# A change to a kernel

A Trainium2 kernel in raw Bass. Each change is traced through the code before it is run; then its result is given, and at the end why.

## The inputs

From the reference program:

~~~python
D_MODEL = 2048
BATCH = 1
SEQ = 256
DEPTH = 1
HEAD_DIM = 128
N_HEADS_DSA = 8
N_HEADS_MOBA = 8
KV_LATENT = 256
IDX_HEADS = 16
IDX_DIM = 64
DSA_TOPK_MAX = 256
MOBA_BLOCK = 256
MOBA_TOPK_MAX = 3
N_MEM = 256
N_HEADS_MEM = 4
D_FF = -(-8 * D_MODEL // (3 * 256)) * 256
ATTN_Q_BLOCK = 128
MOBA_Q_BLOCK = 64
DSA_WIDTH = N_HEADS_DSA * HEAD_DIM
MOBA_WIDTH = N_HEADS_MOBA * HEAD_DIM
MEM_WIDTH = N_HEADS_MEM * HEAD_DIM
SPLIT_SIZES = (DSA_WIDTH, KV_LATENT, IDX_HEADS * IDX_DIM, IDX_DIM, IDX_HEADS,
               MOBA_WIDTH, MOBA_WIDTH, MOBA_WIDTH, D_MODEL, D_MODEL)
IN_WIDTH = sum(SPLIT_SIZES)
ALPHA = (2.0 * DEPTH) ** 0.25
BETA = (8.0 * DEPTH) ** -0.25
LN_EPS = 1e-5
D_MIX = D_MODEL
D_FOURIER = D_MIX // 2
N_FOURIER_GROUPS = 4
FOURIER_GROUP = D_FOURIER // N_FOURIER_GROUPS
D_MLSTM = D_MIX - D_FOURIER
N_MLSTM_HEADS = 4
HEAD_V = D_MLSTM // N_MLSTM_HEADS
HEAD_QK = HEAD_V // 2
D_QK = N_MLSTM_HEADS * HEAD_QK
N_GATES = 4 * N_MLSTM_HEADS
CHUNK = 64
def setup_inputs(seed=0):
    out = dict(first_inputs(seed))
    for name, value in second_inputs(seed + 1).items():
        if name != "x":
            out[name + "_2"] = value
    return out
def setup_inputs(seed=0):
    import zlib
    import numpy as np
    out = dict(_drawn_inputs(seed))
    spreads = {}
    factors = {'b_gate': 8.0,
     'kv_norm_g': 8.0,
     'idx_k_norm_g': 8.0,
     'idx_k_norm_b': 8.0,
     'norm1_w_2': 8.0,
     'mlstm_norm_w_2': 28.144,
     'norm2_w_2': 8.0,
     'b_conv_2': 8.0,
     'norm_f_w_2': 7.681}
    for name, (base, spread) in spreads.items():
        noise = np.random.default_rng([zlib.crc32(name.encode()), seed]).standard_normal(out[name].shape)
        drawn = base * np.exp(spread * noise) if base else spread * noise
        out[name] = __import__('jax').numpy.asarray(drawn.astype(out[name].dtype))
    for name, factor in factors.items():
        out[name] = (out[name] * factor).astype(out[name].dtype)
    return out
~~~

## The kernel

This version passes the check below. Parts that the changes do not touch are left out, as marked.

~~~python
from contextlib import ExitStack
import numpy as np
import concourse.bass as bass
from concourse import mybir
F32 = mybir.dt.float32
F32R = mybir.dt.float32r
BF16 = mybir.dt.bfloat16
I32 = mybir.dt.int32
ALU = mybir.AluOpType
ACT = mybir.ActivationFunctionType
AX_X = mybir.AxisListType.X
P = 128
S = 256
T = S // P
D = 2048
KT = D // P
HD = 128
# ... lines 18 to 24 left out
FT = FF // P
# ... lines 26 to 39 left out
def block_of(x, n, kt):
    first = S * kt + skew(n, kt)
    return x[:, first:first + S]
def blocks_of(x, n, b):
    first, step = 2 * b * S + skew(n, 2 * b), S + skew(n, 2 * b + 1) - skew(n, 2 * b)
    return x[:, first:first + 2 * step].rearrange("p (k t) -> p k t", k=2)[:, :, 0:S]
TILES = [("latent", 3), ("q_idx", 8), ("v_moba", 8), ("w_uk", 1), ("w_uv", 1),
         ("qk", 24), ("gate_a", 16), ("gates", 32), ("out1", 16), ("k_mem", 4), ("q_mem", 4), ("v_mem", 4), ("o_mem", 4), ("up1", 8 * FC), ("down1", FT),
# ... lines 48 to 52 left out
WIDE = [("out1", 16), ("o_mem", 4), ("down1", FT), ("out2", 16), ("down2", FT)]
# ... lines 54 to 64 left out
COL, NCOL = starts(COLS)
# ... lines 66 to 72 left out
    def mark(self, ins):
        ins.then_inc(self.sem, 1)
        self.n += 1
    def wait(self):
        self.eng.wait_ge(self.sem, at(self.n, self.i, self.per))
# ... lines 78 to 84 left out
def two_blocks(nc, x, xt, memt, stream, w_ada, cols, ln_cols, rows, ln_g, ln_b, norm_f, c_row, gate_bias, dft, out, max_store, gate_store):
    with ExitStack() as ctx:
# ... lines 87 to 100 left out
        xhi = sb("xhi", [P, KT * S + 112 // 4], F32R)
# ... lines 102 to 147 left out
        more_hi = {name: sb(f"more_hi_{name}", [P, 4, 1024], F32R, at - SHIFT) for name, at in
                   (("o_mem", at_pool), ("down1", at_pool2 + 16384), ("out2", at_pool2 + 1024), ("down2", at_pool2))}
# ... lines 150 to 181 left out
        gates_in_rows = [gate_row, sb("gate_row2", [P, D], F32, at_pool2 + 20480)]
        xn = sb("xn", [P, T, D], F32, at_pool)
        modulated = sb("modulated", [P, 2, 512], F32, at_pool + 16384)
# ... lines 185 to 212 left out
        ps = ctx.enter_context(nc.psum_tensor("ps", [P, 8, 512], F32))
# ... lines 214 to 241 left out
        def cut(n):
            return slice(512 * n, 512 * n + 512)
# ... lines 244 to 246 left out
        lo_ready = sem("lo_ready")
# ... lines 248 to 262 left out
        xT_done = sem("xT_done")
        xhi_ready = sem("xhi_ready")
        xlo_ready = sem("xlo_ready")
        shi_ready = sem("shi_ready")
        slo_ready = sem("slo_ready")
# ... lines 268 to 272 left out
        bank_done = sem("bank_done")
# ... lines 274 to 353 left out
        act_out_ready = sem("act_out_ready")
        out_landed = sem("out_landed")
        act_order = sem("act_order")
        dve_order = sem("dve_order")
        def through(g, half=2):
            return 2 * g + half
        def pair(c):
            return ps[:, 2 * (c % 2):2 * (c % 2) + 2, :].rearrange("p b n -> p (b n)")
        def reads(c):
            return c // 2 + 1
        def bank_of(h):
            return (2 * (CH["fourier"] + h // 2) + h % 2) % 4
        block = ctx.enter_context(nc.Block())
        @block.sync
        def _(sp):
            sp.dma_start(xT[:, 0:4], xt[:, 0:4]).then_inc(xT_landed[0], 16)
            sp.dma_start(raw[0][:, D // 2:D], stream[0, :, D // 2:D]).then_inc(raw_landed[0], 16)
            for s in range(1, 4):
                sp.dma_start(xT[:, 4 * s:4 * s + 4], xt[:, 4 * s:4 * s + 4]).then_inc(xT_landed[s], 16)
                sp.dma_start(raw[s][:], stream[s]).then_inc(raw_landed[s], 16)
            with sp.Fori(0, G // 4 - 1) as i:
                for s in range(4):
                    sp.wait_ge(lo_ready, at(2 * s + 2, i, 8))
                    sp.dma_start(raw[s][:], stream[at(s + 4, i, 4)]).then_inc(raw_landed[s], 16)
            for g in range(G // 4 * 4, G):
                sp.wait_ge(lo_ready, 2 * (g - 4) + 2)
                sp.dma_start(raw[g % 4][:], stream[g]).then_inc(raw_landed[g % 4], 16)
            def write(t, k):
                sp.dma_start(out[t * P:(t + 1) * P, cut(k)], xn[:, t, cut(k)]).then_inc(out_landed, 16)
            for k in range(4):
                sp.wait_ge(out_ready, k + 1)
                write(0, k)
# ... lines 386 to 393 stand in the diff
            pool.memset(ident[:], 0.0).then_inc(built, 1)
            pool.memset(ones[:], 1.0).then_inc(built, 1)
            pool.memset(zeros[:], 0.0).then_inc(built, 1)
            pool.memset(expo[:], -0.5).then_inc(built, 1)
            pool.memset(causal[:], 0.0).then_inc(built, 1)
            pool.wait_ge(built, 5)
            pool.affine_select(out=ident[:], in_=ident[:], compare_op=ALU.not_equal, fill=1.0, base=0,
                               pattern=[[-1, P]], channel_multiplier=1).then_inc(built, 1)
            for q0, c0, c1 in ((0, 0, 128), (128, 128, 384)):
                pool.affine_select(out=causal[:, c0:c1], in_=causal[:, c0:c1], compare_op=ALU.is_ge, fill=OUT_OF_SIGHT,
                                   base=q0, pattern=[[-1, c1 - c0]], channel_multiplier=1).then_inc(built, 1)
                pool.iota(iota_i[:, c0:c1], pattern=[[1, c1 - c0]], base=-q0, channel_multiplier=-1).then_inc(built, 1)
            pool.wait_ge(built, 10)
            pool.tensor_copy(dist[:], iota_i[:]).then_inc(built, 1)
            def power(n, w):
                pool.wait_ge(var_ready, n + 1)
                pool.tensor_tensor(rstd(n, 0, w), var(n, 0, w), expo[:, 0:w], ALU.pow).then_inc(rstd_ready, 1)
            power(0, 2)
            power(1, 2)
            pool.wait_ge(sig_ready, 4)
            for n in range(2):
                pool.dma_start(ada[n][:], w_ada[n]).then_inc(ada_landed[n], 16)
            def ada_turns(n0, turns, per):
                with pool.Fori(0, turns) as i:
                    for s in range(per):
                        pool.wait_ge(ada_used, at(n0 + s - 1, i, per))
# ... lines 420 to 428 left out
            for t in range(T):
                for k in range(4):
                    ada_turns(first + 2 + 2 * (up_turns + 4 * t + k), 1, 2)
                    pool.tensor_tensor(res[:, t, cut(k)], res[:, t, cut(k)], gamma_mem[:, cut(k)], ALU.mult).then_inc(mem_scaled, 1)
                    pool.wait_ge(mem_scaled, 4 * t + k + 1)
                    pool.tensor_tensor(res[:, t, cut(k)], res[:, t, cut(k)], beta_mem[:, cut(k)], ALU.add).then_inc(mem_rows_ready, 1)
# ... lines 435 to 447 left out
            def gate_rows(n):
                pool.dma_start(gates_in_rows[n][:], gate_store[n:n + 1].partition_broadcast(P)).then_inc(gate_landed[n], 16)
# ... lines 450 to 467 left out
        def _(act):
            order = Order(act, act_order)
            act.dma_start(raw[0][:, 0:D // 2], stream[0, :, 0:D // 2]).then_inc(first_half_landed, 16)
            act.dma_start(col[:], cols).then_inc(consts_landed, 16)
            act.dma_start(row[:], rows.partition_broadcast(P)).then_inc(consts_landed, 16)
            def params_in_place():
                act.wait_ge(consts_landed, 32)
            def upper(g, i=None, per=0, halves=(0, 1), slot_of=None):
                if g >= G:
                    return
                for half in halves:
                    h = 2 * g + half
                    if g == 0 and half == 0:
                        act.wait_ge(first_half_landed, 16)
                    elif g == 0 or half == 0:
                        act.wait_ge(raw_landed[g % 4], at(16 * (g // 4 + 1), i, 4 * per))
                    if slot_of is not None:
                        act.wait_ge(weights_used, 2 * slot_of + half + 1)
                    elif h >= 4:
                        act.wait_ge(weights_used, at(h - 3, i, 2 * per))
                    act.activation(whi[:, h % 4], raw[g % 4][:, 1024 * half:1024 * half + 1024], ACT.Copy)\
                       .then_inc(hi_ready, 1)
            def x_first_upper(b):
                if b % 2 == 0:
                    act.wait_ge(xT_landed[b // 2], 16)
                act.activation(blocks_of(xhi, 1, b), xT[:, 2 * b:2 * b + 2], ACT.Copy).then_inc(xhi_ready, 1)
            def x_upper(n, b0=0, b1=8, bank=0):
                for b in range(b0, b1):
                    act.wait_ge(xT_done, 8 * (n - 2) + b + 1)
# ... lines 497 to 506 stand in the diff
                                                  bias=shift[:, k:k + 1], scale=scale[:, k:k + 1]))
                    order.wait()
                else:
                    act.wait_ge(odd_modulated, 4 * (n - 3) + b // 2 + 1)
                act.activation(blocks_of(xhi, n, b), modulated[:, b % 2].rearrange("p (k t) -> p k t", k=2), ACT.Copy)\
                   .then_inc(xhi_ready, 1)
            def edge_square(e, t, k):
                act.wait_ge(added, 8 * e + 4 * t + k + 1)
                if e < 2 and k == 0:
                    act.wait_ge(shift_ready, 2 * e + t + 1)
                act.activation(ps[:, 4 * t + k], res[:, t, cut(k)], ACT.Square, bias=shift_of(t) if e < 2 else 0.0,
                               accum_out=square_sums(t, k, 1)).then_inc(edge_sq, 1)
            def edge_squares(e, t, k0=0, k1=4):
                for k in range(k0, k1):
                    edge_square(e, t, k)
            def normed_squares(t):
                for k in range(4):
                    act.wait_ge(normed[t], k + 1)
                    act.activation(ps[:, 4 * t + k], res[:, t, cut(k)], ACT.Square, accum_out=square_sums(t, k, 1))\
                       .then_inc(edge_sq, 1)
            def centred_rows():
                act.wait_ge(offset_ready, 1)
                for k in range(4):
                    act.activation(res[:, 0, cut(k)], res[:, 0, cut(k)], ACT.Identity, bias=offset_of(0), scale=scale_of(0))\
                       .then_inc(chunk_ready[0], 1)
            def scaled_rows(count):
                act.wait_ge(scale_ready, count)
                for k in range(4):
                    act.activation(xn[:, 0, cut(k)], res[:, 0, cut(k)], ACT.Copy, scale=scale_of(0)).then_inc(chunk_ready[0], 1)
            def root(t, count):
                act.wait_ge(edge_var, count)
                act.activation(root_of(t), spread(t), ACT.Sqrt).then_inc(edge_root, 1)
# ... lines 539 to 547 stand in the diff
                upper(g, halves=(1,))
                upper(g + 1)
                for b in range(2, 8):
                    x_upper_scaled(n, b, scale, shift)
                    upper(g + (b + 2) // 2, halves=(b % 2,))
            def read_out(c, g, dst, func=ACT.Copy, half=2, i=None, per=0):
                act.wait_ge(weights_used, at(through(g, half), i, 2 * per))
                if i is not None:
                    params_in_place()
                act.activation(dst, pair(c), func).then_inc(pair_read[c % 2], 1)
            def read_out_rows(c, g, dst, func=ACT.Copy, half=2):
                act.wait_ge(weights_used, through(g, half))
                act.activation(dst, ps[:, 2 * (c % 2):2 * (c % 2) + 2, :], func).then_inc(pair_read[c % 2], 1)
            def tiles4(tensor, k0):
                return tensor[:, k0:k0 + 4].rearrange("p k t -> p (k t)")
            g0 = AT["latent"]
            for b in range(2):
                x_first_upper(b)
            upper(g0)
            for b in range(2, 4):
                x_first_upper(b)
            upper(g0 + 1)
            for b in range(4, 8):
                x_first_upper(b)
            upper(g0 + 2)
            upper(g0 + 3)
            act.wait_ge(pair_read[CH["latent"] % 2], reads(CH["latent"]))
# ... lines 575 to 591 left out
            for n in range(8):
                g = AT["v_moba"] + n
                upper(g + 1)
                for h in (2 * n, 2 * n + 1):
# ... lines 596 to 598 left out
                    act.activation(idx_r[:, h % 2], ps[:, 4 + h % 4], ACT.Relu, scale=IDX_DIM ** -0.5).then_inc(idx_relu, 1)
# ... lines 600 to 618 left out
            with act.Fori(0, 2) as i:
                for q in range(4):
# ... lines 621 to 626 left out
                    for j in range(2):
                        for t, (k0, k1) in enumerate(((0, 128), (128, 384))):
                            act.wait_ge(att_max, at(4 * q + 2 * j + t + 1, i, 16))
                            act.activation(att_e[:, j, k0:k1], att_s[:, j, k0:k1], ACT.Exp, bias=misc(8 + 2 * j + t),
# ... lines 631 to 640 left out
            def gate(n, src, c, i):
# ... lines 642 to 644 left out
                for m in range(4):
                    ins = act.activation(sig[:, n, S * m:S * m + S], src(m), ACT.Sigmoid,
                                         bias=col[:, bass.ds(at(COL["b_gate"] + KT * n + u + m, i, 8), 1)])
# ... lines 648 to 697 left out
            def squares(src, counts, centred, rows=(0, 1), dst=None):
                for t in rows:
                    act.wait_ge(mean_ready if centred else res_ready, counts[t])
                    bias = misc(2 + t) if centred else 0.0
                    act.activation(ps[:, 4 * t:4 * t + 4].rearrange("p b n -> p (b n)") if dst is None else dst[:], src[:, t],
                                   ACT.Square, bias=bias, accum_out=misc(4 + t)).then_inc(sq_ready, 1)
# ... lines 704 to 744 left out
            for h in range(HEADS_MEM):
                act.wait_ge(m_max, h + 1)
                for t in range(T):
                    act.activation(mem_p[:, h, S * t:S * t + S], ps[:, 4 + h, S * t:S * t + S], ACT.Exp, bias=misc(8 + 2 * h + t),
                                   scale=HD ** -0.5, accum_out=misc(24 + 2 * h + t)).then_inc(m_exp, 1)
# ... lines 750 to 758 left out
            wide_start("o_mem")
# ... lines 760 to 764 left out
            more_upper("o_mem", 1)
            more_upper("o_mem", 2)
            upper_of_last("o_mem")
            g0, c0 = AT["up1"], CH["up1"]
            edge_squares(0, 0)
# ... lines 770 to 800 left out
            edge_squares(1, 0)
            root(0, 3)
            upper_of_next(g0)
            edge_squares(1, 1, 0, 1)
            normed_squares(0)
            root(0, 4)
            edge_squares(1, 1, 1, 4)
# ... lines 808 to 816 left out
            for g in range(g0, g0 + 4):
                upper(g + 1)
                if g == g0 + 1:
                    act.wait_ge(g_abs, 1)
                    act.activation(g_e[:], g_e[:], ACT.Exp, scale=-1.0).then_inc(g_exp, 1)
# ... lines 822 to 837 left out
            act.activation(g_m[:], g_m[:], ACT.Exp, scale=-1.0).then_inc(g_floor, 1)
# ... lines 839 to 844 left out
            for n in range(4):
# ... lines 846 to 854 left out
                act.activation(le[:], lx[:], ACT.Exp, scale=-1.0).then_inc(l_e, 1)
# ... lines 856 to 885 left out
            edge_squares(2, 0)
# ... lines 887 to 892 left out
            def middle_tap(q, i):
# ... lines 894 to 897 left out
                for m in range(4):
                    tap = at(COL["w_conv"] + 2 * FT + FT * q + m, i, 4)
                    bias = at(COL["b_conv"] + FT * q + m, i, 4)
                    ins = act.activation(conv[:, q, S * m:S * m + S], pair(c0 + q)[:, S * m:S * m + S], ACT.Identity,
                                         bias=col[:, bass.ds(bias, 1)], scale=col[:, bass.ds(tap, 1)])
# ... lines 903 to 911 left out
                    if s == 2:
                        silu_of_first(i)
            for s in range(4):
                upper(AT["down2"] - 4 + s + 1)
                if s == 0:
                    middle_tap(0, FC - 1)
                if s == 2:
                    silu_of_first(FC - 1)
            act.wait_ge(conv_done, FC)
            first_turn(hid, dhi)
            middle_tap(1, FC - 1)
            g0 = AT["down2"]
            upper(g0 + 1)
            wide_start("down2")
            act.dma_start(gamma[:], norm_f.partition_broadcast(P)).then_inc(ln_landed, 16)
            for s in range(1, 4):
                upper(g0 + s + 1)
            later_turns("down2", hid, 1, FC - 2, dhi)
            act.wait_ge(conv_done, FC + 1)
            sqrt_table()
            last_turn("down2", hid, FC - 1, dhi)
            edge_squares(3, 0)
            root(0, 9)
            edge_squares(3, 1)
            root(1, 10)
            act.wait_ge(weighted, 4)
# ... lines 938 to 943 stand in the diff
            def rest(g, i=None, per=0, halves=(0, 1)):
                if g >= G:
                    return
                for half in halves:
                    h = 2 * g + half
                    dve.wait_ge(hi_ready, at(h + 1, i, 2 * per))
                    dve.tensor_tensor(wlo[:, h % 4], raw[g % 4][:, 1024 * half:1024 * half + 1024], whi[:, h % 4].bitcast(F32),
                                      ALU.subtract).then_inc(lo_ready, 1)
            def x_first_rest(b):
                dve.wait_ge(xhi_ready, b + 1)
                dve.tensor_tensor(blocks_of(xlo, 1, b), xT[:, 2 * b:2 * b + 2], blocks_of(xhi, 1, b).bitcast(F32), ALU.subtract)\
                   .then_inc(xlo_ready, 1)
            def x_rest(n, b0, b1, bank):
                for b in range(b0, b1):
                    dve.wait_ge(xhi_ready, 8 * (n - 1) + b + 1)
                    dve.tensor_tensor(blocks_of(xlo, n, b), ps[:, bank + b].rearrange("p (k t) -> p k t", k=2),
                                      blocks_of(xhi, n, b).bitcast(F32), ALU.subtract)\
                       .then_inc(xlo_ready, 1)
            def x_odd_scaled(n, b, scale, shift):
                dve.wait_ge(xT_done, 8 * (n - 2) + b + 1)
                if b >= 2:
                    dve.wait_ge(xlo_ready, 8 * (n - 1) + b - 1)
                for f in range(2):
                    k = 2 * b + f
                    ins = dve.tensor_scalar(modulated[:, 1, S * f:S * f + S], ps[:, 4 + b % 4, S * f:S * f + S],
                                            scale[:, k:k + 1], shift[:, k:k + 1], ALU.mult, ALU.add)
                ins.then_inc(odd_modulated, 1)
            def x_rest_scaled(n, b):
                dve.wait_ge(xhi_ready, 8 * (n - 1) + b + 1)
# ... lines 973 to 980 stand in the diff
                for b in range(2, 8):
                    if b % 2 == 1:
                        x_odd_scaled(n, b, scale, shift)
                    x_rest_scaled(n, b)
                    rest(g + (b + 1) // 2, halves=((b + 1) % 2,))
                rest(g + 4, halves=(1,))
            def modulation(n, i=None, per=0):
                slot = n % 2
                dve.wait_ge(ada_landed[slot], at(16 * (n // 2 + 1), i, 8 * per))
                dve.scalar_tensor_tensor(out=ada[slot][:], in0=ada[slot][:], scalar=1.0, in1=cb[:], op0=ALU.mult, op1=ALU.mult,
                                         accum_out=mod[:, bass.ds(at(n, i, per), 1)]).then_inc(ada_used, 1)
            g0, wide_n = AT["latent"], LATENT + IDX_DIM + IDX_HEADS
            for b in range(2):
                x_first_rest(b)
            rest(g0)
            for b in range(2, 4):
                x_first_rest(b)
            rest(g0 + 1)
            for b in range(4, 8):
                x_first_rest(b)
            rest(g0 + 2)
            rest(g0 + 3)
            dve.wait_ge(weights_used, through(g0 + 2))
            dve.wait_ge(built, 11)
            order.mark(dve.tensor_copy(kw[:], ps[:, 0:2, LATENT:wide_n]))
            dve.tensor_copy(ckv[:], ps[:, 0:2, 0:LATENT]).then_inc(pair_read[0], 1)
# ... lines 1007 to 1068 left out
            def best_rounds(n):
                for _ in range(n):
                    order.wait()
                    for t, (work, _, _) in enumerate(seen):
                        order.mark(dve.max(best8[:, t], work))
                    order.wait()
                    for t, (work, _, _) in enumerate(seen):
# ... lines 1076 to 1100 left out
            with dve.Fori(0, 2) as i:
                order.enter(i, 24)
                for q in range(4):
                    g = g0 + 2 * q
                    for j, mask in enumerate((chosen, causal)):
# ... lines 1106 to 1109 left out
                    for j in range(2):
# ... lines 1111 to 1115 left out
                        for t, (k0, k1) in enumerate(((0, 128), (128, 384))):
                            dve.tensor_reduce(misc(8 + 2 * j + t), att_s[:, j, k0:k1], AX_X, ALU.max, negate=True)\
                               .then_inc(att_max, 1)
                    for j in range(2):
# ... lines 1120 to 1122 left out
                        for t, (k0, k1) in enumerate(((0, 128), (128, 384))):
# ... lines 1124 to 1134 left out
            def first_turn(name, src, hi=shi, lo=slo):
                for s in range(4):
                    dve.wait_ge(shi_ready, SRC[name] + s + 1)
                    dve.tensor_tensor(lo[:, s], src[:, s], hi[:, s].bitcast(F32), ALU.subtract).then_inc(slo_ready, 1)
# ... lines 1139 to 1143 left out
            def later_turns(name, src, n0, turns, ada0=None, hi=shi, lo=slo):
                g0, k0 = AT[name] + 4 * n0, SRC[name] + 4 * n0
                def turn(i):
                    for s in range(4):
                        dve.wait_ge(shi_ready, at(k0 + s + 1, i, 4))
                        dve.tensor_tensor(lo[:, s], src[:, at(4 * n0 + s, i, 4)], hi[:, s].bitcast(F32), ALU.subtract)\
                           .then_inc(slo_ready, 1)
# ... lines 1151 to 1158 left out
            def more_rest(name, s):
                g = AT[name] + SIZE[name] - 4 + s
                for half in range(2):
                    b = 2 * (s - 1) + half
                    dve.wait_ge(hi_ready, 2 * g + half + 1)
                    dve.tensor_tensor(more_lo[:, b], raw[g % 4][:, 1024 * half:1024 * half + 1024], more_hi[name][:, b].bitcast(F32),
                                      ALU.subtract).then_inc(lo_ready, 1)
            def last_turn(name, src, n0, hi=shi, lo=slo):
                for s in range(4):
                    dve.wait_ge(shi_ready, SRC[name] + 4 * n0 + s + 1)
                    dve.tensor_tensor(lo[:, s], src[:, 4 * n0 + s], hi[:, s].bitcast(F32), ALU.subtract).then_inc(slo_ready, 1)
# ... lines 1170 to 1214 left out
            def bank_ready(e, t, k, g):
                if (t, k) == (1, 3):
                    dve.wait_ge(weights_used, through(g))
                else:
                    dve.wait_ge(bank_done, 7 * e + 4 * t + k + 1)
            def add_bank(e, t, k, g):
                bank_ready(e, t, k, g)
                dve.scalar_tensor_tensor(out=res[:, t, cut(k)], in0=res[:, t, cut(k)], scalar=ALPHA, in1=ps[:, 4 * t + k],
                                         op0=ALU.mult, op1=ALU.add, accum_out=sums(t, k, 1)).then_inc(added, 1)
                if k == 0:
                    dve.wait_ge(added, 8 * e + 4 * t + 1)
                    dve.tensor_scalar(shift_of(t), sums(t, 0, 1), -4.0 / D, None, ALU.mult).then_inc(shift_ready, 1)
                if k == 2:
                    dve.wait_ge(added, 8 * e + 4 * t + 3)
                    order.mark(dve.tensor_reduce(scratch(t), sums(t, 0, 3), AX_X, ALU.add))
            def add_banks(e, t, g):
                for k in range(4):
                    add_bank(e, t, k, g)
# ... lines 1233 to 1275 left out
            def gated(e, t, k, g, gate_row):
                bank_ready(e, t, k, g)
                dve.tensor_tensor(xn[:, t, cut(k)], ps[:, 4 * t + k], gate_row[:, cut(k)], ALU.mult).then_inc(gated_ready, 1)
            def add_gated(e, t, k):
                dve.wait_ge(gated_ready, 8 * (e - 2) + 4 * t + k + 1)
                dve.tensor_tensor(res[:, t, cut(k)], res[:, t, cut(k)], xn[:, t, cut(k)], ALU.add).then_inc(added, 1)
# ... lines 1282 to 1287 left out
            def second_gated(e, k, g, gate_row):
                gated(e, 1, k, g, gate_row)
                add_gated(e, 1, k)
# ... lines 1291 to 1323 left out
                dve.tensor_scalar(misc(8 + 2 * h, 2), misc(32 + 2 * h, 2), -HD ** -0.5, None, ALU.mult).then_inc(m_max, 1)
            rest(g0 + 2)
            for h in range(HEADS_MEM):
                dve.wait_ge(m_exp, 2 * h + 2)
                order.mark(dve.reciprocal(misc(24 + 2 * h, 2), misc(24 + 2 * h, 2)))
                order.wait()
                for t in range(T):
                    dve.tensor_scalar(mem_p[:, h, S * t:S * t + S], mem_p[:, h, S * t:S * t + S], misc(24 + 2 * h + t), None,
                                      ALU.mult).then_inc(m_p, 1)
                if h == 1:
                    rest(g0 + 3)
            rest(g0 + 4)
            for h in range(HEADS_MEM):
                dve.wait_ge(shi_ready, SRC["o_mem"] + h + 1)
                dve.tensor_tensor(slo[:, h], ps[:, 4 + h, 0:S], shi[:, h].bitcast(F32), ALU.subtract).then_inc(slo_ready, 1)
            more_rest("o_mem", 1)
            more_rest("o_mem", 2)
            rest(AT["o_mem"] + 3)
            g0, c0, n0 = AT["up1"], CH["up1"], 4 * ADA_OUT + 4
            def centre(k):
                dve.tensor_scalar(res[:, 1, cut(k)], res[:, 1, cut(k)], minus_mean(1), scale_of(1), ALU.add, ALU.mult)\
                   .then_inc(chunk_ready[1], 1)
            add_banks(0, 0, g0 - 1)
            mean(0, 0)
            off_centre(0)
            centred_variance(0, 4)
            scale_from_root(0, 1)
# ... lines 1351 to 1358 stand in the diff
            centred_variance(1, 8)
            scale_from_root(1, 2)
            for k in range(4):
                centre(k)
            dve.wait_ge(ln_cols_landed, 16)
            first_chunk(3, g0, ln_col, ln_col[:, KT:2 * KT])
            def up_tiles(it, i=None):
                g, c = g0 + 8 * it, c0 + 2 * it
                for s in range(4 if it == 0 else 0, 8):
                    rest(g + s + 1, i, 8)
                    if it == 0:
                        modulation(n0 + s - 4)
                    if s == 7:
                        if it == FC - 1:
                            first_turn("down1", hid, dhi, dlo[0])
                        dve.wait_ge(weights_used, at(through(g + s), i, 16))
                        dve.wait_ge(pair_read[c % 2], at(reads(c), i, 1))
                        dve.tensor_tensor(hid[:, bass.ds(at(4 * it, i, 4), 4)].rearrange("p k t -> p (k t)"), pair(c + 1), silu[:],
                                          ALU.mult).then_inc(pair_read[(c + 1) % 2], 1)
                    if it > 0 and s % 4 != 3:
                        modulation(n0 + ADA_UP * it - 2 + s - s // 4, i, ADA_UP)
            up_tiles(0)
            with dve.Fori(0, FC - 2) as i:
                up_tiles(1, i)
            up_tiles(FC - 1)
            n0 += FC * ADA_UP - 2
# ... lines 1385 to 1394 left out
            def scaled_rows():
                for k in range(4):
                    dve.tensor_scalar(xn[:, 1, cut(k)], res[:, 1, cut(k)], scale_of(1), None, ALU.mult).then_inc(chunk_ready[1], 1)
            def widen(t, k, squared):
                dve.wait_ge(edge_sq, squared)
                order.mark(dve.scalar_tensor_tensor(out=res[:, t, cut(k)], in0=res[:, t, cut(k)], scalar=minus_mean(t),
                                                    in1=gamma[:, cut(k)], op0=ALU.add, op1=ALU.mult))
            def normalise(t):
                order.wait()
                for k in range(4):
                    dve.scalar_tensor_tensor(out=res[:, t, cut(k)], in0=res[:, t, cut(k)], scalar=scale_of(t), in1=beta[:, cut(k)],
# ... lines 1406 to 1412 left out
            add_bank(1, 1, 0, g0 - 1)
            scale_from_root(0, 3)
            normalise(0)
            add_bank(1, 1, 1, g0 - 1)
            mean_square(0, 17)
            scale_from_root(0, 4)
            add_bank(1, 1, 2, g0 - 1)
            add_bank(1, 1, 3, g0 - 1)
# ... lines 1421 to 1439 left out
            for d in range(2):
                for n, dst in enumerate((g_in, g_fo)):
# ... lines 1442 to 1559 left out
                rest(g + 4)
                exponents(n)
                decayed(n)
            halves_of_tokens(1)
            halves_of_width(0)
            halves_of_width(1)
            head_sums(LH - 1)
            halves_of_width(2)
            head_norm(LH - 1)
            halves_of_width(3)
            first_turn("out2", mixT)
            head_scaled(LH - 1)
            mirrored(0)
            head_gated(LH - 1)
            rest(AT["out2"] + 1)
            for h in range(1, LH):
                mirrored(h)
            for s in range(1, 4):
                rest(AT["out2"] + s + 1)
            dve.wait_ge(mix_f, LH)
            later_turns("out2", mixT, 1, 2)
            scales(4 * KT, "norm2")
            last_turn("out2", mixT, 3)
            dve.wait_ge(gate_landed[0], 16)
            g0, c0 = AT["up2"], CH["up2"]
            first_gated(2, g0 - 1, gates_in_rows[0])
            mean_square(0, 28)
# ... lines 1587 to 1594 stand in the diff
            scaled_rows()
            dve.wait_ge(mod_ready, 2)
            first_chunk(5, g0, scale_col, mod[:, 3 * KT:4 * KT])
            dve.memset(misc(40), 0.0).then_inc(conv_done, 1)
            def side_taps(q, side, i):
                if side == 0:
                    dve.wait_ge(conv_mid, at(q + 1, i, 2))
                else:
                    order.wait()
                bank = pair(c0 + q)
                to, fro = (1, 0) if side == 0 else (0, 1)
                for m in range(4):
                    tap = at(COL["w_conv"] + 4 * FT * side + FT * q + m, i, 4)
                    ins = dve.scalar_tensor_tensor(
                        out=conv[:, q, S * m + to:S * m + to + S - 1], in0=bank[:, S * m + fro:S * m + fro + S - 1],
                        scalar=col[:, bass.ds(tap, 1)], in1=conv[:, q, S * m + to:S * m + to + S - 1], op0=ALU.mult, op1=ALU.add)
                    if side == 0:
                        order.mark(ins)
                if side == 1:
                    ins.then_inc(pair_read[(c0 + q) % 2], 1)
            def beside(s, i):
                if s % 4 < 2:
                    side_taps(s // 4, s % 4, i)
                if s == 6:
                    dve.wait_ge(silu_ready, at(1, i, 1))
                    dve.wait_ge(pair_read[(c0 + 1) % 2], at(reads(c0 + 1), i, 1))
                    dve.tensor_tensor(hid[:, bass.ds(at(0, i, 4), 4)].rearrange("p k t -> p (k t)"), conv[:, 1], silu[:],
# ... lines 1622 to 1639 left out
            first_gated(3, G - 1, gates_in_rows[1])
            mean_square(0, 36)
            scale_from_root(0, 9)
            for k in range(4):
                dve.scalar_tensor_tensor(out=xn[:, 0, cut(k)], in0=res[:, 0, cut(k)], scalar=scale_of(0), in1=gamma[:, cut(k)],
                                         op0=ALU.mult, op1=ALU.mult).then_inc(out_ready, 1)
            for k in range(4):
                second_gated(3, k, G - 1, gates_in_rows[1])
                dve.wait_ge(added, 8 * 3 + 4 + k + 1)
                dve.tensor_tensor(xn[:, 1, cut(k)], res[:, 1, cut(k)], gamma[:, cut(k)], ALU.mult).then_inc(weighted, 1)
            mean_square(1, 40)
            scale_from_root(1, 10)
            for k in range(2):
                dve.tensor_scalar(xn[:, 1, cut(k)], xn[:, 1, cut(k)], scale_of(1), None, ALU.mult).then_inc(out_ready, 1)
        @block.tensor
        def _(pe):
            def transposed_block(n, src, b):
                for t in range(T):
                    pe.wait_ge(chunk_ready[t], 4 * (n - 3) + b // 2 + 1)
                if b >= 4:
                    pe.wait_ge(xlo_ready, 8 * (n - 1) + b - 3)
# ... lines 1661 to 1664 left out
                ins.then_inc(xT_done, 1)
# ... lines 1666 to 1672 left out
            def tokens(n):
                return (lambda kt: block_of(xhi, n, kt)), (lambda kt: block_of(xlo, n, kt))
# ... lines 1675 to 1679 left out
            def product(g, half, c, form, left, k0, ks, width, first, last, i=None, per=0, fresh=None):
                h = 2 * g + half
                if fresh is not None:
                    pe.wait_ge(xlo_ready, 8 * (fresh - 1) + (k0 + ks + 1) // 2)
                pe.wait_ge(lo_ready, at(h + 1, i, 2 * per))
                hi, lo = (w[:, h % 4, 0:ks * width].rearrange("p (k n) -> p k n", k=ks) for w in (whi, wlo))
                lhi, llo = left
                for k in range(ks):
                    kt = k0 + k
                    begins, ends = first and k == 0, last and k == ks - 1
                    for m in range(width // P if form == "T" else T):
                        for n, (w, a) in enumerate(((hi, lhi), (hi, llo), (lo, lhi))):
# ... lines 1692 to 1708 left out
            def wide_tile(g, k, s, i=None, left=(shi, slo), first=False, reads_of=(), rows_first=False):
                hi, lo = left
                steps = [(half, t) for half in range(2) for t in range(T)]
                if s == 3:
                    steps.sort(key=lambda step: step[1])
                if first:
                    steps = [(half, t) for half in range(2) for t in reversed(range(T))]
                if rows_first:
                    steps.sort(key=lambda step: step[1])
                pe.wait_ge(slo_ready, at(k + 1, i, 4))
                for n_step, (half, t) in enumerate(steps):
                    h = 2 * g + half
                    if t == 0 or first:
                        pe.wait_ge(lo_ready, at(h + 1, i, 8))
                    if rows_first and t == 1:
                        pe.wait_ge(mix_m, 2 * LH)
                    if first and t == 0:
                        for c in reads_of:
                            if c % 2 == half:
                                pe.wait_ge(pair_read[half], reads(c))
                    for a, w in ((hi, whi), (hi, wlo), (lo, whi)):
                        for n in range(2):
                            ins = pe.matmul(ps[:, 4 * t + 2 * half + n], a[:, s, P * t:P * t + P],
                                            w[:, h % 4, 512 * n:512 * n + 512], start=first and a is hi and w is whi, stop=False,
                                            skip_group_check=True)
                    if n_step == 3 or (s < 3 and not rows_first and n_step == 1):
                        ins.then_inc(weights_used, 1)
                    elif (s == 3 or rows_first) and n_step == 2:
                        ins.then_inc(weights_used, 1)
                    elif s == 3 and n_step == 1:
                        ins.then_inc(first_rows_done, 1)
            def last_four(name, g, k, left):
                hi, lo = left
                begins = SIZE[name] == 4
                def sources_and_weights(s, half):
                    if s in (1, 2):
                        upper, lower = more_hi[name][:, 2 * (s - 1) + half], more_lo[:, 2 * (s - 1) + half]
                    else:
                        upper, lower = whi[:, (2 * (g + s) + half) % 4], wlo[:, (2 * (g + s) + half) % 4]
                    return (hi, upper), (hi, lower), (lo, upper)
# ... lines 1749 to 1768 stand in the diff
                            ins = step(1, s, n, a, w, m)
                            if (n, s, m) == (2, 0, 0):
                                ins.then_inc(weights_used, 1)
                        if n == 3 or (n == 1 and s < 3):
                            ins.then_inc(weights_used, 1)
                        elif s == 3:
                            ins.then_inc(bank_done, 1)
            def wide(name, turns, left=(shi, slo), reads_of=(), rows_first=False):
                g0, k0 = AT[name], SRC[name]
                if turns > 1:
                    for s in range(4):
                        wide_tile(g0 + s, k0 + s, s, None, left, s == 0, reads_of, s == 0 and rows_first)
                    with pe.Fori(0, turns - 1 if name == "out1" else turns - 2) as i:
                        for s in range(4):
                            wide_tile(g0 + 4 + s, k0 + 4 + s, s, i, left)
                if name != "out1":
                    last_four(name, g0 + 4 * turns - 4, k0 + 4 * turns - 4, left)
            g, c = AT["latent"], CH["latent"]
            for n in range(6):
                product(g + n // 2, n % 2, c, "N", tokens(1), 3 * n, min(3, KT - 3 * n), LATENT + IDX_DIM + IDX_HEADS, n == 0,
                        n == 5, fresh=1)
            g, c = AT["q_idx"], CH["q_idx"]
            bank_pair(c)
            for s in range(4):
                for half in range(2):
                    product(g + s, half, c, "T", tokens(1), 4 * s + 2 * half, 2, 512, s == 0 and half == 0, s == 3 and half == 1)
# ... lines 1795 to 1834 left out
            with pe.Fori(0, 2) as i:
                for q in range(4):
# ... lines 1837 to 1839 left out
                    for n in range(4):
                        product(g0 + 2 * q + n // 2, n % 2, c, "T", tokens(1), 8 * (q % 2) + 2 * n, 2, 512, q % 2 == 0 and n == 0,
                                q % 2 == 1 and n == 3, i, 8)
                        if n == 0:
                            pe.wait_ge(qv_ready, at(4 * q + 4, i, 16))
                            pe.wait_ge(att_free, at(2 * q + 1, i, 8))
                            for j, k0 in enumerate((24, 16)):
# ... lines 1847 to 1874 left out
            def queries_beside(half):
                if half in (6, 7):
                    pe.wait_ge(res_ready, 3)
                    for b in range(4 * half - 24, 4 * half - 20):
                        if b >= 4:
                            pe.wait_ge(xlo_ready, 8 + b - 3)
# ... lines 1881 to 1885 left out
                        ins.then_inc(xT_done, 1)
# ... lines 1887 to 1917 left out
            wide("o_mem", 1)
# ... lines 1919 to 1924 left out
            first_chunk(4, "lstm_q", xn)
# ... lines 1926 to 1932 left out
            def gate_columns():
                pe.wait_ge(g_floor, 1)
                for n, src in enumerate((g_a, g_m)):
# ... lines 1936 to 1939 left out
                for n, first in enumerate((2 * KT, 5 * KT)):
# ... lines 1941 to 1951 left out
            def l_values(h):
                pe.wait_ge(l_p, h + 1)
                for d in range(2):
                    for t in range(T):
                        mine = [b for b in BLOCKS if b[0] == d and b[2] <= P * t < b[3]]
                        for n, (_, st, t0, _, c0) in enumerate(mine):
# ... lines 1958 to 1967 left out
            def heads_beside(n):
                def step(half):
                    if half == 1:
                        gate_columns() if n == 0 else l_values(n - 1)
                    if half == 4 and n >= 1:
                        l_transposed(n - 1)
                    if half == 5:
                        l_products(n)
                return step
# ... lines 1977 to 2014 left out
            first_chunk(5, "up2", xn)
# ... lines 2016 to 2111 left out
~~~

## The check

Each version is built for the chip and then run in the instruction-level simulator with its race detector on. The run must end, and the outputs must be finite and agree with the reference within bounds. A version can fail by a data race, a semaphore race, a deadlock, NaN or inf, wrong values, a read of memory that it has not written, or a refusal by the build. The simulator fills memory that was never written with NaN and refuses most reads of bytes that still belong to an earlier tile.

## Change 1, to the kernel above

~~~diff
--- before.py
+++ after.py
@@ -386,8 +386,6 @@
             for k in range(2):
                 sp.wait_ge(out_ready, 4 + k + 1)
                 write(1, k)
-                sp.wait_ge(act_out_ready, k + 1)
-                write(1, 2 + k)
             sp.wait_ge(out_landed, 16 * 4 * T)
         @block.gpsimd
         def _(pool):
@@ -497,10 +495,16 @@
                     act.activation(blocks_of(xhi, n, b), ps[:, bank + b].rearrange("p (k t) -> p k t", k=2), ACT.Copy)\
                        .then_inc(xhi_ready, 1)
             def x_upper_scaled(n, b, scale, shift):
+                if b == 0:
+                    act.wait_ge(xT_done, 8 * (n - 2) + 1)
+                    for k in range(2):
+                        ins = act.activation(block_of(xhi, n, k), ps[:, 4, S * k:S * k + S], ACT.Identity, bias=shift[:, k:k + 1],
+                                             scale=scale[:, k:k + 1])
+                    ins.then_inc(xhi_ready, 1)
+                    return
                 if b % 2 == 0:
                     act.wait_ge(xT_done, 8 * (n - 2) + b + 1)
-                    if b >= 2:
-                        act.wait_ge(xlo_ready, 8 * (n - 1) + b - 1)
+                    act.wait_ge(xlo_ready, 8 * (n - 1) + b - 1)
                     for f in range(2):
                         k = 2 * b + f
                         order.mark(act.activation(modulated[:, 0, S * f:S * f + S], ps[:, 4 + b % 4, S * f:S * f + S], ACT.Identity,
@@ -539,9 +543,8 @@
             def upper_of_next(g):
                 upper(g, halves=(0,), slot_of=g - 4)
             def second_squares(e, g):
-                edge_squares(e, 1, 0, 2)
                 upper_of_next(g)
-                edge_squares(e, 1, 2, 4)
+                edge_squares(e, 1)
             def first_chunk(n, g, scale, shift):
                 x_upper_scaled(n, 0, scale, shift)
                 x_upper_scaled(n, 1, scale, shift)
@@ -938,6 +941,8 @@
             act.wait_ge(scale_ready, 10)
             for k in range(2, 4):
                 act.activation(xn[:, 1, cut(k)], xn[:, 1, cut(k)], ACT.Copy, scale=scale_of(1)).then_inc(act_out_ready, 1)
+                act.wait_ge(act_out_ready, k - 1)
+                act.dma_start(out[P:2 * P, cut(k)], xn[:, 1, cut(k)]).then_inc(out_landed, 16)
         @block.vector
         def _(dve):
             order = Order(dve, dve_order)
@@ -973,8 +978,13 @@
                 dve.tensor_tensor(blocks_of(xlo, n, b), modulated[:, b % 2].rearrange("p (k t) -> p k t", k=2),
                                   blocks_of(xhi, n, b).bitcast(F32), ALU.subtract).then_inc(xlo_ready, 1)
             def first_chunk(n, g, scale, shift):
+                dve.wait_ge(xT_done, 8 * (n - 2) + 1)
+                for k in range(2):
+                    order.mark(dve.tensor_scalar(modulated[:, 0, S * k:S * k + S], ps[:, 4, S * k:S * k + S], scale[:, k:k + 1],
+                                                 shift[:, k:k + 1], ALU.mult, ALU.add))
+                order.wait()
+                x_rest_scaled(n, 0)
                 x_odd_scaled(n, 1, scale, shift)
-                x_rest_scaled(n, 0)
                 x_rest_scaled(n, 1)
                 rest(g, halves=(1,))
                 rest(g + 1, halves=(0,))
@@ -1351,8 +1361,8 @@
             offset_from_scale(0)
             add_bank(0, 1, 0, g0 - 1)
             add_bank(0, 1, 1, g0 - 1)
+            add_bank(0, 1, 2, g0 - 1)
             rest(g0, halves=(0,))
-            add_bank(0, 1, 2, g0 - 1)
             add_bank(0, 1, 3, g0 - 1)
             mean(0, 1)
             off_centre(1)
@@ -1587,8 +1597,8 @@
             scale_from_root(0, 7)
             second_gated(2, 0, g0 - 1, gates_in_rows[0])
             second_gated(2, 1, g0 - 1, gates_in_rows[0])
+            second_gated(2, 2, g0 - 1, gates_in_rows[0])
             rest(g0, halves=(0,))
-            second_gated(2, 2, g0 - 1, gates_in_rows[0])
             second_gated(2, 3, g0 - 1, gates_in_rows[0])
             mean_square(1, 32)
             scale_from_root(1, 8)
@@ -1749,20 +1759,21 @@
                 def step(t, s, n, a, w, m):
                     return pe.matmul(ps[:, 4 * t + n], a[:, s, P * t:P * t + P], w[:, 512 * (n % 2):512 * (n % 2) + 512],
                                      start=begins and s == 0 and m == 0, stop=s == 3 and m == 2, skip_group_check=True)
-                for s in range(4):
+                whole = 3 if name == "o_mem" else 2
+                for s in range(whole):
                     pe.wait_ge(slo_ready, k + s + 1)
                     for half in range(2):
                         pe.wait_ge(lo_ready, 2 * (g + s) + half + 1)
-                        passes = sources_and_weights(s, half)
-                        if s < 3:
-                            for m, (a, w) in enumerate(passes):
-                                for n in (2 * half, 2 * half + 1):
-                                    step(0, s, n, a, w, m)
-                        else:
+                        for m, (a, w) in enumerate(sources_and_weights(s, half)):
                             for n in (2 * half, 2 * half + 1):
-                                for m, (a, w) in enumerate(passes):
-                                    ins = step(0, s, n, a, w, m)
-                                ins.then_inc(bank_done, 1)
+                                step(0, s, n, a, w, m)
+                for n in range(4):
+                    for s in range(whole, 4):
+                        pe.wait_ge(slo_ready, k + s + 1)
+                        pe.wait_ge(lo_ready, 2 * (g + s) + n // 2 + 1)
+                        for m, (a, w) in enumerate(sources_and_weights(s, n // 2)):
+                            ins = step(0, s, n, a, w, m)
+                    ins.then_inc(bank_done, 1)
                 for n in range(4):
                     for s in range(4):
                         for m, (a, w) in enumerate(sources_and_weights(s, n // 2)):
~~~

### Trace

1. Hunks, in order.
 - SP: drops the `act_out_ready` waits and `write(1, 2 + k)`.
 - ACT `x_upper_scaled`: for b = 0, writes xhi blocks 0 and 1 straight from `ps[:, 4]`, with one `xhi_ready` increment.
 - ACT `second_squares`: `upper_of_next(g)` moves ahead of all four squares.
 - ACT tail: issues two output DMAs on `out_landed`.
 - DVE `first_chunk`: computes `modulated[:, 0]` from `ps[:, 4]`, then the remainder of block 0, then odd block 1.
 - DVE, twice: the third bank of row 1 moves ahead of `rest(g0, halves=(0,))`.
 - PE `last_four`: row 0 takes `whole` tiles across banks (2, or 3 for o_mem), then finishes bank by bank.

2. Output. Does SP's `out_landed` total still come out? SP now issues four writes for row 0 and two for row 1, 6 × 16 = 96. ACT issues two, 32. The sum is 128 and `16 * 4 * T` is 128. ACT waits `act_out_ready` at k - 1, which is 1 for k = 2 and 2 for k = 3. Each value is reached by the activation just before, so each DMA reads finished data. `out[P:2 * P, cut(k)]` equals the old `write(1, k)` target. The only printed wait on `out_landed` is for the full total, so a mixed partial count misleads nothing. This closes.

3. `x_upper_scaled` at b = 0, n = 3. ACT waits `xT_done` at 8·1 + 1 = 9, then reads `ps[:, 4, 0:256]` and `ps[:, 4, 256:512]`, writing `block_of(xhi, 3, 0)` and `block_of(xhi, 3, 1)`. `blocks_of` for b = 0 starts at the skew of block 0 and steps by the difference of skews, so it names the same two blocks. The increment sits on the second activation only. ScalarE is strict FIFO by the Trainium skill's PSUM page, so the first is complete too. `xhi_ready` rises by one for the pair, as before.

4. The DVE counterpart at n = 3: `dve.wait_ge(xT_done, 8 * (n - 2) + 1)`, also 9. It then runs `dve.tensor_scalar(modulated[:, 0, ...], ps[:, 4, S * k:S * k + S], ...)` for k = 0 and 1. Both scalars are [P, 1] columns and there is one PSUM tensor input, so the operands are legal. `order.wait()` follows both marks, covering the same-engine read in `x_rest_scaled(n, 0)`. That also waits `xhi_ready` at 17, which ACT supplies. Hi and lo come from two separate computations of scale·x + shift, but lo is the DVE value minus hi, so any rounding difference is absorbed. Values close.

5. Does anything order ACT's reads of bank 4 against DVE's? Both streams are released by the same `xT_done` value, 9.
 - DVE's first dependency on ACT here is the `xhi_ready` wait in `x_rest_scaled(n, 0)`, after DVE's bank reads.
 - ACT's first dependency on DVE is `odd_modulated` in `x_upper_scaled(n, 1)`, after ACT's bank reads.
 - Earlier, for n = 3, DVE waits `ln_cols_landed`; that may delay DVE but it is not ordered after an ACT bank read.
 So neither pair of reads precedes the other. The same happens at n = 5, with both waiting for 25.

6. Is read against read harmless? Both accesses cover 128 partitions of one 2 KiB bank. The Trainium skill's PSUM page says two engines on one bank and quadrant at once collide, ScalarE read with VectorE read included, with wrong data for the readers. The hardware does not arbitrate. The old form put them apart: ACT took even b, banks 4 and 6, and DVE took odd b, banks 5 and 7; block 0's remainder came from SBUF `modulated`. Other printed sharing is handed over: `x_rest` reads a bank only after ACT's `xhi_ready`, and `side_taps(q, 0)` waits `conv_mid`. The new access has no such handover. This stands as a bank conflict.

7. `modulated[:, 0]` reuse. DVE writes and reads it for b = 0. ACT overwrites it for b = 2 after `act.wait_ge(xlo_ready, 8 * (n - 1) + b - 1)`, for n = 3 the value 17, which is block 0's remainder finishing. For b = 4 it is 19, block 2's remainder. Ordered.

8. PE overwriting bank 4: `transposed_block` for b = 4 waits `xlo_ready` at 8·2 + 1 = 17. Block 0's remainder follows DVE's own bank reads through `order.wait()`, and follows ACT's through `xhi_ready`. No write can reach bank 4 during those reads.

9. Deadlock at block 0 to 1: DVE emits block 0's remainder, then `x_odd_scaled(n, 1)`. The remainder waits only on ACT's block 0, which itself has no wait on DVE. ACT's block 1 waits `odd_modulated`, which DVE then supplies. It proceeds.

10. `last_four`, row 0. With `whole` = 2, s = 0 and 1 cover banks 0 to 3. Then n = 0 takes s = 2, 3 in half 0 and increments `bank_done`; n = 3 ends with half 1. Per bank the twelve matmuls are the same set, start at (s, m) = (0, 0) where `begins`, stop at (3, 2). `bank_done` gets 4 here and 3 in row 1, seven per edge as `bank_ready` expects. For n = 0 the waits are `lo_ready` 2(g+2)+1 and 2(g+3)+1; the second also implies the earlier tiles if the counts come in order. Tiles 1 and 2 sit in `more_hi` and `more_lo`. Tile 3 shares ring slots with g + 1, which is not in the ring, so it need not wait for tile 0's release in row 1. For o_mem, `whole` = 3 leaves the old order. The producer `upper_of_last` is left out, but the old row 0 also needed tile 3 before row 1.

11. The moved upper. `upper_of_next(g)` waits `weights_used` 2(g-4)+1, the first row-1 release, at n = 1, s = 0. PE reaches it without needing a square of row 1. DVE's `add_bank(0, 1, 2)` waits `bank_done` 7, from row 1 bank 2, also independent of ACT's upper. DVE's later `rest(g0, halves=(0,))` needs that upper, which ACT now issues sooner. Row-1 squares need `added` and `shift_ready`, which come from earlier DVE lines. No cycle.

12. Weighing. Counts, values and progress hold in the printed lines. The one fault is the new simultaneous read of bank 4 by ACT and DVE after the same `xT_done` value, met first at n = 3. The engines are released together, so overlap is likely rather than remote. The remaining uncertainty is whether the detector treats two reads of a bank as a conflict, as the chip does. The forecast is a PSUM bank conflict.

Verdict before the run: it fails with a data race (chance of passing: 36 in 100).

### Result

The version failed with a data race.

~~~text
PsumBankConflict: PSUM bank conflict (core 0): Activation READ(ps) and the earlier DVE READ(ps) both use PSUM bank 4, partitions 0-31, and nothing orders them: the earlier instruction is DVE instruction #619 and engine Activation is only synchronized with DVE instructions through #614.
Prior Instruction I-4390 : DVE TensorScalarPtr out=[dt.float32@modulated_133_set+256:[[1024, 128], [1, 256]]] in=[dt.float32@ps_set+2304:[[4096, 128], [1, 256]], dt.float32@ln_col_118_set+1:[[32, 128], [1, 1]], dt.float32@ln_col_118_set+17:[[32, 128], [1, 1]]] op0=AluOpType.mult reverse0=False op1=AluOpType.add reverse1=False apply_transpose=False is_tensor_scalar_addr=False is_scalar_tensor_tensor=False is_tensor_tensor_scan=False negate_second_output=False  update:S[dve_order]++1
Current Instruction I-1772 : ACT Activation wait:S[xT_done]>=9 out=[dt.float32r@xhi_55_set+28:[[4124, 128], [1, 256]]] in=[dt.float32@ps_set+2048:[[4096, 128], [1, 256]], dt.float32@ln_col_118_set+16:[[32, 128], [1, 1]], dt.float32@ln_col_118_set:[[32, 128], [1, 1]], 0] func=ActivationFunctionType.Identity 
~~~

## Trying a fix

Steps 5 and 6 found it. ACT's wait `xT_done` >= 9 is n = 3; it reads ps+2048, k = 0, while DVE's prior read is ps+2304, k = 1: bank 4 both. Making DVE wait for ACT's `xhi_ready` inside `first_chunk` also mends n = 5.

~~~diff
--- before.py
+++ after.py
@@ -980,4 +980,5 @@
             def first_chunk(n, g, scale, shift):
                 dve.wait_ge(xT_done, 8 * (n - 2) + 1)
+                dve.wait_ge(xhi_ready, 8 * (n - 1) + 1)
                 for k in range(2):
                     order.mark(dve.tensor_scalar(modulated[:, 0, S * k:S * k + S], ps[:, 4, S * k:S * k + S], scale[:, k:k + 1],
~~~

At n = 3 DVE now waits for 17 and at n = 5 for 33, counts that ACT reaches only after both its reads of bank 4. ACT's block 0 needs nothing from DVE's new reads, so no cycle forms, and `x_rest_scaled(n, 0)` already asked for the same count. No total changes. The remaining risk is a second fault in `last_four` or the moved squares, whose surrounding lines are partly left out. Chance of passing: 85 in 100.

The patched version passed the check.

The run confirms that holding DVE's bank 4 reads behind ACT's `xhi_ready` orders them; it says nothing of a chip, since the patched version was run only in the simulator. The patch cures the fault at n = 3 and n = 5, and keeps ACT's direct read and DVE's recomputation. It gives up the overlap of those reads. The other hunks passed with it, but no run tested one of them alone.

## Why change 1 failed

The deciding rule is in the Trainium skill's PSUM page and the message: two engines on one bank and quadrant collide, reads against reads included, even at disjoint columns. By that page a chip would be harmed when the reads overlap: `PSUM_COLLISION`, status 1004, and wrong data. Before the change ACT alone read bank 4 for block 0, and DVE took the remainder from `modulated` in SBUF after `xhi_ready`.

The trace in hindsight. The forecast before the first run was right, and by the reported cause: steps 5 and 6 decided it.

Step 10's phrase that tile 3 "shares ring slots with g + 1, which is not in the ring" holds. `whi[:, (2 * (g + s) + half) % 4]` puts tiles g + 1 and g + 3 on the same slots, and tile 1 sits in `more_hi`, so the conclusion about those slots survives. Its view of `upper_of_last` rested on left-out lines.

Two phrases elsewhere are wrong, though their conclusions stand. In step 3, `blocks_of` steps by `S` plus the difference of skews, not by the difference alone. In step 11, not every row-1 square rests on DVE lines before `rest(g0, halves=(0,))`: the square of bank 3 needs `add_bank(0, 1, 3, g0 - 1)`, which follows it. There is no cycle, because ACT issues the upper before all four squares.

Step 12's doubt whether the detector counts two reads is settled by READ against READ in the message. The patched version keeps every hunk of the change, so its pass agrees with steps 2, 10 and 11 in the simulator only. It also agrees with steps 4, 7 and 8: the recomputed block 0 gave values within the bounds, and the reuse of `modulated[:, 0]` and of bank 4 raised no race.

To carry over. When a change has ScalarE and VectorE each read one PSUM bank in the same quadrant, as here in place of a handed-over copy, check that something orders the two reads: release by the same semaphore value orders neither, and disjoint columns of one bank do not help.
